# A change to a kernel

A Trainium2 kernel in Tile. Each change is traced through the code before it is run; then its result is given, and at the end why.

## The inputs

From the reference program:

~~~python
D_MODEL = 1024
BATCH = 1
SEQ = 256
DEPTH = 2
N_HEADS = 8
KV_HEADS = 2
GROUP = N_HEADS // KV_HEADS
HEAD_DIM = 64
Q_DIM = N_HEADS * HEAD_DIM
KV_DIM = KV_HEADS * HEAD_DIM
WINDOW = 128
BLOCK = 128
NUM_BUCKETS = 32
MAX_DISTANCE = 128
CONV_DIM = 512
CONV_WIDTH = 31
N_BRANCHES = 2
GATE_DIM = N_BRANCHES * D_MODEL
IN_DIM = Q_DIM + 2 * KV_DIM + 2 * CONV_DIM + GATE_DIM
D_FF = 2816
PLE_DIM = 256
NEG_INF = -1e9
kernel_name = "hybrid_gated_swa_conformer_encoder"
_drawn_inputs = setup_inputs
def setup_inputs(seed: int = 0) -> dict:
    key = jax.random.key(seed)
    ks = jax.random.split(key, 26)
    f32 = jnp.float32
    def w(k, shape, fan_in):
        return jax.random.normal(k, shape, f32) * (fan_in ** -0.5)
    def gain(k, shape):
        return 1.0 + 0.02 * jax.random.normal(k, shape, f32)
    L, D = DEPTH, D_MODEL
    return {
        "x": jax.random.normal(ks[0], (BATCH, SEQ, D), f32),
        "p": jax.random.normal(ks[1], (DEPTH, BATCH, SEQ, PLE_DIM), f32),
        "rel_bias": 0.1 * jax.random.normal(ks[2], (NUM_BUCKETS, N_HEADS), f32),
        "norm_ffn1": gain(ks[3], (L, D)),
        "w_ffn1_in": w(ks[4], (L, D, 2 * D_FF), D),
        "w_ffn1_out": w(ks[5], (L, D_FF, D), D_FF),
        "norm_mix": gain(ks[6], (L, D)),
        "w_in": w(ks[7], (L, D, IN_DIM), D),
        "q_norm": gain(ks[8], (L, HEAD_DIM)),
        "k_norm": gain(ks[9], (L, HEAD_DIM)),
        "sink": 0.5 * jax.random.normal(ks[10], (L, N_HEADS), f32),
        "conv_w": w(ks[11], (L, CONV_WIDTH, CONV_DIM), CONV_WIDTH),
        "conv_b": 0.02 * jax.random.normal(ks[12], (L, CONV_DIM), f32),
        "conv_ln_g": gain(ks[13], (L, CONV_DIM)),
        "conv_ln_b": 0.02 * jax.random.normal(ks[14], (L, CONV_DIM), f32),
        "w_attn_out": w(ks[15], (L, Q_DIM, D), Q_DIM),
        "w_conv_out": w(ks[16], (L, CONV_DIM, D), CONV_DIM),
        "w_o": w(ks[17], (L, D, D), D),
        "norm_ffn2": gain(ks[18], (L, D)),
        "w_ffn2_in": w(ks[19], (L, D, 2 * D_FF), D),
        "w_ffn2_out": w(ks[20], (L, D_FF, D), D_FF),
        "norm_pe": gain(ks[21], (L, D)),
        "w_pe_gate": w(ks[22], (L, D, D), D),
        "w_pe_proj": w(ks[23], (L, PLE_DIM, D), PLE_DIM),
    }
def setup_inputs(seed=0):
    import zlib
    import numpy as np
    out = dict(_drawn_inputs(seed))
    spreads = {}
    factors = {'rel_bias': 8.0,
     'norm_ffn1': 5.686,
     'norm_mix': 6.101,
     'q_norm': 8.0,
     'k_norm': 8.0,
     'sink': 8.0,
     'conv_b': 14.215,
     'conv_ln_g': 18.909,
     'conv_ln_b': 24.563,
     'norm_ffn2': 6.232,
     'norm_pe': 64.0}
    for name, (base, spread) in spreads.items():
        noise = np.random.default_rng([zlib.crc32(name.encode()), seed]).standard_normal(out[name].shape)
        drawn = base * np.exp(spread * noise) if base else spread * noise
        out[name] = __import__('jax').numpy.asarray(drawn.astype(out[name].dtype))
    for name, factor in factors.items():
        out[name] = (out[name] * factor).astype(out[name].dtype)
    return out
~~~

## The kernel

This version passes the check below.

~~~python
import math
from contextlib import ExitStack
import concourse.bass as bass
import concourse.tile as tile
from concourse import mybir
from concourse.masks import make_identity
from concourse._compat import with_exitstack
F32 = mybir.dt.float32
F32R = mybir.dt.float32r
AF = mybir.ActivationFunctionType
ALU = mybir.AluOpType
AX = mybir.AxisListType
P = 128
T = 256
D = 1024
KD = D // P
L = 2
FF = 2816
KF = FF // P
HD = 64
QD = 512
CD = 512
KC = CD // P
TAPS = 31
PAD = TAPS // 2
GROUP = 4
NH = 8
PLE = 256
NREL = 512
NEG = -1e9
LOOK = 6
RAW_BUFS = 4
BACKGROUND = 800
WEIGHTS_LAG = 100
ATTN = 7
W_BUFS = 7
class Weights:
    def __init__(self, tc, raw_pool, w_pool):
        self.tc, self.nc = tc, tc.nc
        self.raw_pool, self.w_pool = raw_pool, w_pool
        self.units, self.specs = [], []
        self.raw, self.ready, self.held, self.hooks = {}, {}, {}, []
        self.next_load = self.next_prep = self.next_get = 0
        self.rest, self.pin, self.lag = 0, None, 0
    def unit(self, k, n, sources):
        self.units.append((k, n, sources))
        return len(self.units) - 1
    def spec(self, k, n, pieces):
        self.specs.append((k, n, pieces, False))
    def raw_spec(self, unit, k, c0, n):
        self.specs.append((k, n, [(unit, 0, c0, 0, n)], True))
    def limit(self):
        held = [p[0] for s in self.specs[self.next_get : self.next_prep] if s[3] for p in s[2]]
        return min(held) + RAW_BUFS - 1 if held else len(self.units) - 1
    def load_upto(self, u):
        while self.next_load <= min(u, self.limit(), len(self.units) - 1):
            k, n, sources = self.units[self.next_load]
            t = self.raw_pool.tile([P, KD * 256], F32, name="raw", tag="raw")
            v = t[:, : k * n].rearrange("p (k n) -> p k n", n=n)
            for place, src in sources:
                self.nc.sync.dma_start(place(v), src)
            self.raw[self.next_load] = v
            self.next_load += 1
    def prep_upto(self, i):
        nc = self.nc
        while self.next_prep <= min(i, len(self.specs) - 1):
            k, n, pieces, as_is = self.specs[self.next_prep]
            for u, *_ in pieces:
                self.load_upto(u + RAW_BUFS - 2)
                if u >= self.next_load:
                    return
            if as_is:
                ((u, k0, s0, _, w),) = pieces
                self.ready[self.next_prep] = self.raw[u][:, k0 : k0 + k, s0 : s0 + w]
                self.next_prep += 1
                continue
            hi = self.w_pool.tile([P, KD * P], F32R, name="w_hi")
            lo = self.w_pool.tile([P, KD * P], F32R, name="w_lo")
            hv = hi[:, : k * n].rearrange("p (k n) -> p k n", n=n)
            lv = lo[:, : k * n].rearrange("p (k n) -> p k n", n=n)
            for u, k0, s0, d0, w in pieces:
                src = self.raw[u][:, k0 : k0 + k, s0 : s0 + w]
                parts = (
                    nc.scalar.copy(out=hv[:, :, d0 : d0 + w], in_=src),
                    nc.vector.tensor_tensor(
                        out=lv[:, :, d0 : d0 + w],
                        in0=src,
                        in1=hv[:, :, d0 : d0 + w].bitcast(F32),
                        op=ALU.subtract,
                    ),
                )
                if self.pin:
                    for ins in parts:
                        self.pin(ins)
                    self.pin = None
            self.ready[self.next_prep] = (hv, lv)
            self.next_prep += 1
    def later(self, n, fn):
        self.hooks.append((self.next_get + n - 1, fn))
    def finish(self):
        for _, fn in self.hooks:
            fn()
        self.hooks = []
    def get(self):
        i = self.next_get
        due = [fn for at, fn in self.hooks if at <= i]
        self.hooks = [h for h in self.hooks if h[0] > i]
        for fn in due:
            fn()
        p0 = self.tc.cur_priority
        self.tc.cur_priority = p0 + self.lag
        self.prep_upto(i + LOOK - self.rest)
        self.tc.cur_priority = p0
        self.next_get += 1
        return self.ready.pop(i)
@with_exitstack
def encoder_kernel(ctx: ExitStack, tc: tile.TileContext, a: dict, out: bass.AP):
    nc = tc.nc
    PS = bass.MemoryType.PSUM
    const = ctx.enter_context(tc.tile_pool(name="const", bufs=1))
    raw_pool = ctx.enter_context(tc.tile_pool(name="raw_pool", bufs=RAW_BUFS))
    w_pool = ctx.enter_context(tc.tile_pool(name="w_pool", bufs=W_BUFS))
    gap0 = ctx.enter_context(tc.tile_pool(name="gap0", bufs=1))
    xp = ctx.enter_context(tc.tile_pool(name="xp", bufs=1))
    tmp = ctx.enter_context(tc.tile_pool(name="tmp", bufs=2))
    gap1 = ctx.enter_context(tc.tile_pool(name="gap1", bufs=1))
    for gap in (gap0, gap1):
        nc.gpsimd.memset(gap.tile([P, 16], F32, name="gap"), 0.0)
    dram = ctx.enter_context(tc.tile_pool(name="dram", bufs=1, space=bass.MemoryType.DRAM))
    mmp = ctx.enter_context(tc.tile_pool(name="mmp", bufs=4, space=PS))
    atp = ctx.enter_context(tc.tile_pool(name="atp", bufs=2, space=PS))
    def mm_tile(name):
        return mmp.tile([P, 512], F32, name=name, tag="mm")
    def at_tile(name):
        return atp.tile([P, 1024], F32, name=name, tag="at")
    ident = const.tile([P, P], F32, name="ident")
    make_identity(nc, ident)
    x_ld = raw_pool.tile([P, 2, D], F32, name="x_ld", tag="raw")
    xv = a["x"][0].rearrange("(t p) d -> p t d", p=P)
    for i in range(4):
        s = slice(i * 256, (i + 1) * 256)
        nc.sync.dma_start(x_ld[:, :, s], xv[:, :, s])
    col = {}
    par = const.tile([P, 96], F32, name="par")
    def load_params(tile_, rows, load):
        r0 = 0
        for name in rows:
            if name in ("q_norm", "k_norm"):
                for hf in range(2):
                    load(tile_[r0 : r0 + L, hf * HD : (hf + 1) * HD], a[name])
                r0 += L
                continue
            n = a[name].shape[1] // P
            load(tile_[r0 : r0 + L * n, :], a[name].rearrange("l (k p) -> (l k) p", p=P))
            r0 += L * n
    def place_params(tile_, rows, c0):
        r0 = 0
        for name in rows:
            n = 1 if name in ("q_norm", "k_norm") else a[name].shape[1] // P
            col[name] = (c0 + r0, n)
            r0 += L * n
        ps = at_tile("ps_par")
        nc.tensor.transpose(ps[:, :r0], tile_[:r0, :], ident[:r0, :r0])
        nc.scalar.copy(out=par[:, c0 : c0 + r0], in_=ps[:, :r0])
        return c0 + r0
    rows_first = const.tile([L * KD, P], F32, name="rows_first")
    load_params(rows_first, ("norm_ffn1",), nc.scalar.dma_start)
    ws = Weights(tc, raw_pool, w_pool)
    def whole(v):
        return v
    def cols_unit(w, k, c0, n):
        return ws.unit(k, n, [(whole, w[: k * P, c0 : c0 + n].rearrange("(k p) n -> p k n", p=P))])
    def ffn_specs(w_in, w_out, quick=False):
        for j in range(KF // 2):
            if quick and j == 0:
                for c in range(2):
                    for c0 in (0, FF):
                        u = cols_unit(w_in, KD, c0 + c * P, P)
                        ws.spec(KD, P, [(u, 0, 0, 0, P)])
                continue
            ug = cols_unit(w_in, KD, j * 256, 256)
            uu = cols_unit(w_in, KD, FF + j * 256, 256)
            for c in range(2):
                ws.spec(KD, P, [(ug, 0, c * P, 0, P)])
                ws.spec(KD, P, [(uu, 0, c * P, 0, P)])
        for f in range(KD // 2):
            us = [
                ws.unit(n, 256, [(whole, w_out[k0 * P : (k0 + n) * P, f * 256 : (f + 1) * 256].rearrange("(k p) n -> p k n", p=P))])
                for k0, n in KGROUPS
            ]
            for c in range(2):
                for u, (_, n) in zip(us, KGROUPS):
                    ws.spec(n, P, [(u, 0, c * P, 0, P)])
    KGROUPS = [(0, 8), (8, 7), (15, 7)]
    def mix_specs(l):
        w = a["w_in"][l]
        c0 = QD + 2 * P
        def conv_specs(j, n):
            uv = cols_unit(w, KD, c0 + j * P, n * P)
            ug = cols_unit(w, KD, c0 + CD + j * P, n * P)
            for c in range(n):
                ws.spec(KD, P, [(uv, 0, c * P, 0, P)])
                ws.spec(KD, P, [(ug, 0, c * P, 0, P)])
        conv_specs(0, 2)
        ukv = cols_unit(w, KD, QD, 256)
        for i in range(2):
            ws.spec(KC, 256, [(ukv, i * KC, 0, 0, 256)])
        for i in range(2):
            uq = cols_unit(w[i * KC * P : (i + 1) * KC * P], KC, 0, QD)
            for k in range(0, KC, 2):
                ws.spec(2, QD, [(uq, k, 0, 0, QD)])
        conv_specs(2, 2)
        g0 = QD + 2 * P + 2 * CD
        for j in range(8):
            u = cols_unit(w, KD, g0 + j * 256, 256)
            for c in range(2):
                ws.spec(KD, P, [(u, 0, c * P, 0, P)])
        w = a["w_attn_out"][l]
        for j in range(2):
            src = w[:, j * 512 : (j + 1) * 512].rearrange("(v c p) n -> v p c n", v=2, p=HD)
            u = ws.unit(KC, 512, [
                (lambda v: v[0:HD], src[0]),
                (lambda v: v[HD : 2 * HD], src[1]),
            ])
            for c in range(2):
                ws.raw_spec(u, KC, c * 256, 256)
        w = a["w_conv_out"][l]
        for j in range(2):
            u = cols_unit(w, KC, j * 512, 512)
            for c in range(2):
                ws.raw_spec(u, KC, c * 256, 256)
        w = a["w_o"][l]
        for j in range(4):
            u = cols_unit(w, KD, j * 256, 256)
            for c in range(2):
                ws.spec(KD, P, [(u, 0, c * P, 0, P)])
    def pe_specs(l):
        up = cols_unit(a["w_pe_proj"][l], 2, 0, 1024)
        for c in range(2):
            ws.spec(2, 512, [(up, 0, c * 512, 0, 512)])
        for j in range(4):
            u = cols_unit(a["w_pe_gate"][l], KD, j * 256, 256)
            for c in range(2):
                ws.spec(KD, P, [(u, 0, c * P, 0, P)])
    for l in range(L):
        ffn_specs(a["w_ffn1_in"][l], a["w_ffn1_out"][l], quick=l == 0)
        mix_specs(l)
        ffn_specs(a["w_ffn2_in"][l], a["w_ffn2_out"][l])
        pe_specs(l)
    ones_d = const.tile([P, P], F32, name="ones_d")
    nc.gpsimd.memset(ones_d, 1.0 / D)
    eps6 = const.tile([P, 1], F32, name="eps6")
    nc.gpsimd.memset(eps6, 1e-6)
    eps5 = const.tile([P, 1], F32, name="eps5")
    nc.gpsimd.memset(eps5, 1e-5)
    def pcol(name, l, k):
        c0, n = col[name]
        return par[:, c0 + l * n + k : c0 + l * n + k + 1]
    def mm3(ps, w, x, first=True, last=True, k0=0, x_k0=0, n_k=None, cols=slice(0, P)):
        (wh, wl), (xh, xl) = w, x
        n_k = wh.shape[1] if n_k is None else n_k
        for k in range(n_k):
            kx = x_k0 + k
            f, e = first and k == 0, last and k == n_k - 1
            nc.tensor.matmul(ps, wh[:, k0 + k, cols], xh[:, kx, :], start=f, stop=False)
            nc.tensor.matmul(ps, wh[:, k0 + k, cols], xl[:, kx, :], start=False, stop=False)
            nc.tensor.matmul(ps, wl[:, k0 + k, cols], xh[:, kx, :], start=False, stop=e)
    def pair(name, x, fresh):
        if not fresh:
            ps = mm_tile(name).rearrange("p (c t) -> p c t", c=2)
            return ps, [lambda c=c: mm3(ps[:, c, :], ws.get(), x) for c in range(2)]
        ps = at_tile(name).rearrange("p (c t) -> p c t", c=2)[:, :, :T]
        w = []
        def start(c):
            w.append(ws.get())
            mm3(ps[:, c, :], w[c], x, last=False, n_k=KD - 1)
        def end():
            start(1)
            for c in range(2):
                mm3(ps[:, c, :], w[c], x, first=False, k0=KD - 1, x_k0=KD - 1, n_k=1)
        return ps, [lambda: start(0), end]
    x32 = xp.tile([P, KD, T], F32, name="x32", tag="x32")
    def new_x(tag, name):
        return (
            xp.tile([P, KD, T], F32R, name=name + "h", tag=tag + "h"),
            xp.tile([P, KD, T], F32R, name=name + "l", tag=tag + "l"),
        )
    pending = []
    def flush():
        while pending and gate.ready:
            pending.pop(0)()
    def flush_urgent():
        with tc.high_priority(offset=300):
            flush()
    def group(products, evac):
        for i, fn in enumerate(products):
            fn()
            if i == 0:
                flush()
        pending.append(evac)
    def rsqrt_of(ps, eps, name, **kw):
        sd = tmp.tile([P, T], F32, name="sd", bufs=1)
        nc.scalar.activation(out=sd, in_=ps, func=AF.Sqrt, bias=eps)
        r = tmp.tile([P, T], F32, name=name, **kw)
        nc.vector.reciprocal(out=r, in_=sd)
        return r
    def newton(r, v, n):
        t = tmp.tile([P, n], F32, name="nwt", tag=f"nwt{n}")
        nc.gpsimd.tensor_tensor(out=t, in0=r, in1=r, op=ALU.mult)
        nc.gpsimd.tensor_tensor(out=t, in0=t, in1=v, op=ALU.mult)
        nc.gpsimd.tensor_scalar(out=t, in0=t, scalar1=-0.5, scalar2=1.5, op0=ALU.mult, op1=ALU.add)
        nc.gpsimd.tensor_tensor(out=r, in0=r, in1=t, op=ALU.mult)
    def table(func):
        tc.keep_in_program_order(nc.scalar.preload_act_table(func))
    class gate:
        ready = True
    class Stat:
        def __init__(self):
            self.acc = None
        def add(self, src):
            if self.acc is None:
                self.acc = tmp.tile([P, T], F32, name="sq_acc", bufs=1)
                nc.scalar.activation(out=self.acc, in_=src, func=AF.Square)
                return
            sq = tmp.tile([P, T], F32, name="sq")
            nc.scalar.activation(out=sq, in_=src, func=AF.Square)
            nc.gpsimd.tensor_tensor(out=self.acc, in0=self.acc, in1=sq, op=ALU.add)
        def finish(self, after, tokens=False):
            gate.ready = False
            ws.later(after, lambda: self.done(tokens))
            return self
        def done(self, tokens):
            ps = mm_tile("ps_stat")
            nc.tensor.matmul(ps[:, :T], ones_d, self.acc, start=True, stop=True)
            if tokens:
                for t in range(2):
                    nc.tensor.matmul(
                        ps[:, T + 2 * t : T + 2 * t + 2], self.acc[:, t * P : (t + 1) * P], ones_d[:, 0:2],
                        start=True, stop=True,
                    )
            gate.ready = True
            self.r = rsqrt_of(ps[:, :T], eps6, "r_x", bufs=1)
            if tokens:
                m = ps[:, T : T + 4]
                sd = tmp.tile([P, 4], F32, name="sd_tok")
                nc.scalar.activation(out=sd, in_=m, func=AF.Sqrt, bias=eps6)
                self.r_tok = tmp.tile([P, 4], F32, name="r_tok")
                nc.vector.reciprocal(out=self.r_tok, in_=sd)
                self.eps_tok = tmp.tile([P, 4], F32, name="eps_tok")
                nc.vector.tensor_scalar(
                    out=self.eps_tok, in0=m, scalar1=1e-6, scalar2=1e-6, op0=ALU.add, op1=ALU.mult
                )
    def emit_x(k, gain, xn, stat):
        src = x32[:, k, :]
        nc.scalar.activation(out=xn[0][:, k, :], in_=src, func=AF.Copy, scale=gain)
        nc.vector.scalar_tensor_tensor(
            out=xn[1][:, k, :], in0=src, scalar=gain, in1=xn[0][:, k, :].bitcast(F32),
            op0=ALU.mult, op1=ALU.subtract,
        )
        stat.add(src)
    def bcast(r, n):
        return r.unsqueeze(1).broadcast_to([P, n, T])
    def split(dst, src, c=None):
        hi, lo = dst
        nc.scalar.copy(out=hi, in_=src)
        nc.vector.tensor_tensor(out=lo, in0=src, in1=hi.bitcast(F32), op=ALU.subtract)
    x_cur = new_x("xa", "x0")
    stat = Stat()
    with tc.manual_schedule(engines={mybir.EngineType.Activation, mybir.EngineType.DVE}):
        n_par = place_params(rows_first, ("norm_ffn1",), 0)
        xT = {}
        def keep_x(k):
            copy = nc.scalar.copy if k % 2 else nc.vector.tensor_copy
            copy(out=x32[:, k, :], in_=xT[k])
        for k in range(KD):
            xT[k] = (mm_tile if 2 <= k < 6 else at_tile)("ps_xt")[:, :T]
            for t in range(2):
                nc.tensor.transpose(xT[k][:, t * P : (t + 1) * P], x_ld[:, t, k * P : (k + 1) * P], ident)
            gain = pcol("norm_ffn1", 0, k)
            xh, xl = (x[:, k, :] for x in x_cur)
            nc.scalar.activation(out=xh, in_=xT[k], func=AF.Copy, scale=gain)
            nc.vector.scalar_tensor_tensor(
                out=xl, in0=xT[k], scalar=gain, in1=xh.bitcast(F32), op0=ALU.mult, op1=ALU.subtract
            )
            if k >= 2:
                keep_x(k - 2)
        ws.prep_upto(0)
        keep_x(KD - 2)
        keep_x(KD - 1)
        ws.prep_upto(1)
        for k in range(KD):
            stat.add(x32[:, k, :])
    r_cur = stat.finish(5)
    late = {}
    rows_late = ("norm_mix", "norm_ffn2", "norm_pe", "conv_b", "conv_ln_g", "conv_ln_b", "q_norm", "k_norm")
    def late_loads(hp):
        def load(dst, src):
            tc.keep_in_program_order(nc.sync.dma_start(dst, src))
        rows = hp.tile([80, P], F32, name="rows_late")
        load_params(rows, rows_late, load)
        cw_ld = hp.tile([TAPS * KC, L, P], F32, name="cw_ld")
        for l in range(L):
            load(cw_ld[:, l, :], a["conv_w"][l].rearrange("t (c p) -> (t c) p", p=P))
        onehot = hp.tile([33, NREL], F32, name="onehot")
        load(onehot, a["onehot"])
        rb = const.tile([33, NH], F32, name="rb")
        nc.gpsimd.memset(rb[32:33, :], NEG)
        load(rb[0:32, :], a["rel_bias"])
        sink = const.tile([P, L * NH], F32, name="sink")
        load(sink, a["sink"].rearrange("l h -> (l h)").partition_broadcast(P))
        late["sink"] = sink
        late["ld"] = rows, cw_ld, onehot, rb
    def late_params():
        place_params(late["ld"][0], rows_late, n_par)
    def late_tables(hp):
        rows, cw_ld, onehot, rb = late.pop("ld")
        cw = const.tile([P, L, TAPS, KC], F32, name="cw")
        for l in range(L):
            ps = at_tile("ps_cw")
            nc.tensor.transpose(ps[:, : TAPS * KC], cw_ld[:, l, :], ident[: TAPS * KC, : TAPS * KC])
            nc.scalar.copy(out=cw[:, l].rearrange("p t c -> p (t c)"), in_=ps[:, : TAPS * KC])
        late["cw"] = cw
        kg = const.tile([P, L], F32, name="kg")
        cq, ck = col["q_norm"][0], col["k_norm"][0]
        nc.vector.scalar_tensor_tensor(
            out=kg, in0=par[:, cq : cq + L], scalar=HD ** -0.5, in1=par[:, ck : ck + L], op0=ALU.mult, op1=ALU.mult
        )
        late["kg"] = kg
        ps = at_tile("ps_rb")
        nc.tensor.matmul(ps[:NH, :NREL], rb, onehot, start=True, stop=True)
        tb = hp.tile([NH, NREL], F32, name="tb")
        nc.vector.tensor_copy(tb, ps[:NH, :NREL])
        late["tb"] = tb
    def late_write():
        tb_d = dram.tile([NH, NREL], F32, name="tb_d")
        tc.keep_in_program_order(nc.sync.dma_start(tb_d, late.pop("tb")))
        late["tb_d"] = tb_d
    def late_bias():
        bias = const.tile([P, NH, 3 * P], F32, name="bias")
        base = late.pop("tb_d")[:, :]
        skew = bass.AP(base.tensor, base.offset, [[1, P], [NREL, NH], [1, 3 * P]])
        tc.keep_in_program_order(nc.sync.dma_start(bias, skew))
        late["bias"] = bias
    def ffn(hp, l, x_in, stat_in, gain_name, xn, stat, hooks):
        h = (
            hp.tile([P, KF, T], F32R, name="h_hi"),
            hp.tile([P, KF, T], F32R, name="h_lo"),
        )
        def gate_up(j):
            ps, products = pair("ps_gu", x_in, j == 0)
            def evac():
                gu = tmp.tile([P, 2, T], F32, name="gu")
                nc.vector.tensor_tensor(
                    out=gu, in0=ps, in1=bcast(stat_in.r, 2), op=ALU.mult
                )
                sg = tmp.tile([P, T], F32, name="sg")
                nc.scalar.activation(out=sg, in_=gu[:, 0, :], func=AF.Silu)
                hh = tmp.tile([P, T], F32, name="hh")
                nc.vector.tensor_tensor(out=hh, in0=sg, in1=gu[:, 1, :], op=ALU.mult)
                split((h[0][:, j, :], h[1][:, j, :]), hh)
            group(products, evac)
        def down(f):
            ps = mm_tile("ps_fo")
            def evac():
                nc.vector.scalar_tensor_tensor(
                    out=x32[:, f, :], in0=ps[:, :T], scalar=0.5, in1=x32[:, f, :], op0=ALU.mult, op1=ALU.add
                )
                emit_x(f, pcol(gain_name, l, f), xn, stat)
            group(
                [
                    lambda i=i, k0=k0: mm3(ps[:, :T], ws.get(), h, first=i == 0, last=i == 2, x_k0=k0)
                    for i, (k0, n) in enumerate(KGROUPS)
                ],
                evac,
            )
        for j in range(KF):
            if j in hooks:
                hooks[j]()
            gate_up(j)
        for f in range(KD):
            down(f)
        flush_urgent()
    def mix(l, u, st, xn, stat):
        cw, kg, bias, sink = (late[n] for n in ("cw", "kg", "bias", "sink"))
        with tc.tile_pool(name="mix_pool", bufs=1) as mp:
            nc.gpsimd.memset(mp.tile([P, 8], F32, name="gap"), 0.0)
            cpad = mp.tile([P, KC, T + 2 * PAD], F32, name="cpad", tag="cpad")
            nc.gpsimd.memset(cpad[:, :, 0:PAD], 0.0)
            nc.gpsimd.memset(cpad[:, :, PAD + T :], 0.0)
            y = mp.tile([P, KC, T], F32, name="y")
            background = tc.cur_priority + BACKGROUND
            ws.lag = WEIGHTS_LAG
            def tap(i, t):
                src = cpad[:, i, t : t + T]
                w = cw[:, l, t, i : i + 1]
                if t == 0:
                    nc.vector.tensor_scalar(
                        out=y[:, i, :], in0=src, scalar1=w, scalar2=pcol("conv_b", l, i), op0=ALU.mult, op1=ALU.add
                    )
                else:
                    nc.vector.scalar_tensor_tensor(
                        out=y[:, i, :], in0=src, scalar=w, in1=y[:, i, :], op0=ALU.mult, op1=ALU.add
                    )
            def conv_in(i):
                ps, products = pair("ps_c", u, i == 0)
                def evac():
                    cc = tmp.tile([P, 2, T], F32, name="gu")
                    nc.vector.tensor_tensor(
                        out=cc, in0=ps, in1=bcast(st.r, 2), op=ALU.mult
                    )
                    sg = tmp.tile([P, T], F32, name="sg")
                    nc.scalar.activation(out=sg, in_=cc[:, 1, :], func=AF.Sigmoid)
                    nc.vector.tensor_tensor(out=cpad[:, i, PAD : PAD + T], in0=sg, in1=cc[:, 0, :], op=ALU.mult)
                    p0 = tc.cur_priority
                    for t in range(TAPS):
                        tc.cur_priority = background + KC * t + i
                        tap(i, t)
                    tc.cur_priority = p0
                group(products, evac)
            for i in range(2):
                conv_in(i)
            vt = mp.tile([P, 2, P], F32, name="vt")
            kn = mp.tile([P, 2, P], F32, name="kn")
            kT = mp.tile([P, T], F32, name="kT")
            def head_norms(ps, heads):
                n = 2 * heads
                ms = tmp.tile([P, n], F32, name="ms", tag=f"ms{n}", bufs=1)
                r = tmp.tile([P, n], F32, name="rh", tag=f"rh{n}", bufs=1)
                for t in range(2):
                    for h in range(heads):
                        junk = tmp.tile([P, HD], F32, name="junk")
                        nc.scalar.activation(
                            out=junk, in_=ps[:, t, h * HD : (h + 1) * HD], func=AF.Square, scale=HD ** -0.5,
                            accum_out=ms[:, t * heads + h : t * heads + h + 1],
                        )
                for t in range(2):
                    s = slice(t * heads, (t + 1) * heads)
                    nc.gpsimd.tensor_scalar(
                        out=ms[:, s], in0=ms[:, s], scalar1=st.eps_tok[:, 2 * t : 2 * t + 1], scalar2=None, op0=ALU.add
                    )
                nc.scalar.activation(out=r, in_=ms, func=AF.Sqrt)
                nc.vector.reciprocal(out=r, in_=r)
                newton(r, ms, n)
                return r
            def keys_values():
                ps = at_tile("ps_kv").rearrange("p (t n) -> p t n", t=2)
                def half(i):
                    wh, wl = ws.get()
                    for t in range(2):
                        ts = slice(t * P, (t + 1) * P)
                        for k in range(KC):
                            kx = i * KC + k
                            o_ = ps[:, t, 0 : 2 * P]
                            nc.tensor.matmul(o_, u[0][:, kx, ts], wh[:, k, :], start=kx == 0, stop=False)
                            nc.tensor.matmul(o_, u[0][:, kx, ts], wl[:, k, :], start=False, stop=False)
                            nc.tensor.matmul(o_, u[1][:, kx, ts], wh[:, k, :], start=False, stop=kx == KD - 1)
                def evac():
                    for t in range(2):
                        nc.scalar.activation(
                            out=vt[:, t, :], in_=ps[:, t, P : 2 * P], func=AF.Copy,
                            scale=st.r_tok[:, 2 * t : 2 * t + 1],
                        )
                    rk = head_norms(ps, 2)
                    for t in range(2):
                        for h in range(2):
                            s = slice(h * HD, (h + 1) * HD)
                            nc.scalar.activation(
                                out=kn[:, t, s], in_=ps[:, t, s], func=AF.Copy,
                                scale=rk[:, 2 * t + h : 2 * t + h + 1],
                            )
                    ws.later(5, turn)
                def turn():
                    pt = mm_tile("ps_kt")
                    for t in range(2):
                        nc.tensor.transpose(pt[:, t * P : (t + 1) * P], kn[:, t, :], ident)
                    nc.scalar.activation(out=kT, in_=pt[:, :T], func=AF.Copy, scale=kg[:, l : l + 1])
                group([lambda i=i: half(i) for i in range(2)], evac)
            keys_values()
            qn = mp.tile([P, 2, GROUP, 2, HD], F32, name="qn", tag="sqq")
            qT = mp.tile([P, GROUP, T], F32, name="qT")
            def queries():
                ps = at_tile("ps_q").rearrange("p (t n) -> p t n", t=2)
                def part(i):
                    wh, wl = ws.get()
                    for t in range(2):
                        ts = slice(t * P, (t + 1) * P)
                        for k in range(2):
                            kx = 2 * i + k
                            o_ = ps[:, t, :]
                            nc.tensor.matmul(o_, u[0][:, kx, ts], wh[:, k, :], start=kx == 0, stop=False)
                            nc.tensor.matmul(o_, u[0][:, kx, ts], wl[:, k, :], start=False, stop=False)
                            nc.tensor.matmul(o_, u[1][:, kx, ts], wh[:, k, :], start=False, stop=kx == KD - 1)
                def evac():
                    rq = head_norms(ps, NH)
                    for t in range(2):
                        for h in range(NH):
                            nc.scalar.activation(
                                out=qn[:, t, h % GROUP, h // GROUP, :], in_=ps[:, t, h * HD : (h + 1) * HD],
                                func=AF.Copy, scale=rq[:, t * NH + h : t * NH + h + 1],
                            )
                    ws.later(4, turn)
                def turn():
                    pt = at_tile("ps_qt").rearrange("p (c t) -> p c t", c=GROUP)
                    for c in range(GROUP):
                        for t in range(2):
                            nc.tensor.transpose(
                                pt[:, c, t * P : (t + 1) * P], qn[:, t, c].rearrange("p v d -> p (v d)"), ident
                            )
                    for c in range(0, GROUP, 2):
                        nc.scalar.copy(
                            out=qT[:, c : c + 2, :].rearrange("p c (t q) -> p (c t) q", q=P),
                            in_=pt[:, c : c + 2, :].rearrange("p c (t q) -> p (c t) q", q=P)[:, :, ::-1],
                        )
                group([lambda i=i: part(i) for i in range(4)], evac)
            queries()
            o = mp.tile([P, GROUP, T], F32, name="o")
            sc = {}
            o_ps = {}
            def scores(qb, v):
                ps = at_tile("ps_s").rearrange("p (c k) -> p c k", c=GROUP)
                s = mp.tile([P, GROUP, T], F32, name="s", tag="s", bufs=2)
                for c in range(GROUP):
                    nc.tensor.matmul(
                        ps[:, c, :],
                        qT[v * HD : (v + 1) * HD, c, qb * P : (qb + 1) * P],
                        kT[v * HD : (v + 1) * HD, :],
                        start=True, stop=True,
                    )
                off = P - qb * P
                nm = tmp.tile([P, GROUP], F32, name="nm")
                for c in range(GROUP):
                    hd = l * NH + v * GROUP + c
                    nc.vector.tensor_tensor_reduce(
                        out=s[:, c, :], in0=ps[:, c, :], in1=bias[:, v * GROUP + c, off : off + T],
                        scale=1.0, scalar=sink[:, hd : hd + 1], op0=ALU.add, op1=ALU.max,
                        accum_out=nm[:, c : c + 1],
                    )
                nc.gpsimd.tensor_scalar(out=nm, in0=nm, scalar1=-1.0, scalar2=None, op0=ALU.mult)
                den = tmp.tile([P, GROUP], F32, name="den")
                for c in range(GROUP):
                    nc.scalar.activation(
                        out=s[:, c, :], in_=s[:, c, :], func=AF.Exp, bias=nm[:, c : c + 1],
                        accum_out=den[:, c : c + 1],
                    )
                hs = slice(l * NH + v * GROUP, l * NH + (v + 1) * GROUP)
                es = tmp.tile([P, GROUP], F32, name="es")
                nc.gpsimd.tensor_tensor(out=es, in0=nm, in1=sink[:, hs], op=ALU.add)
                nc.scalar.activation(out=es, in_=es, func=AF.Exp)
                nc.gpsimd.tensor_tensor(out=den, in0=den, in1=es, op=ALU.add)
                nc.vector.reciprocal(out=den, in_=den)
                for c in range(GROUP):
                    nc.scalar.activation(out=s[:, c, :], in_=s[:, c, :], func=AF.Copy, scale=den[:, c : c + 1])
                sc[qb, v] = s
            def attend(qb, v):
                s = sc.pop((qb, v))
                ps = at_tile("ps_pt").rearrange("p (b c q) -> p b c q", b=2, c=GROUP)
                for b in range(2):
                    for c in range(GROUP):
                        nc.tensor.transpose(ps[:, b, c, :], s[:, c, b * P : (b + 1) * P], ident)
                pT = mp.tile([P, 2, GROUP * P], F32, name="pTs", tag="pTs", bufs=2)
                nc.scalar.copy(out=pT, in_=ps.rearrange("p b c q -> p b (c q)"))
                sc[qb, v] = pT
            def gather(qb, v):
                pT = sc.pop((qb, v))
                if v == 0:
                    o_ps[qb] = mm_tile("ps_o")
                for b in range(2):
                    nc.tensor.matmul(
                        o_ps[qb][v * HD : (v + 1) * HD, :],
                        vt[:, b, v * HD : (v + 1) * HD], pT[:, b, :],
                        start=b == 0, stop=b == 1,
                    )
                if v == 1:
                    ov = o_ps.pop(qb).rearrange("p (c q) -> p c q", c=GROUP)
                    nc.scalar.copy(out=o[:, :, qb * P : (qb + 1) * P], in_=ov[:, :, ::-1])
            for at, fn in (
                (0, lambda: scores(0, 0)), (1, lambda: scores(0, 1)),
                (3, lambda: attend(0, 0)), (4, lambda: scores(1, 0)), (5, lambda: attend(0, 1)),
                (5, lambda: gather(0, 0)), (6, lambda: scores(1, 1)), (7, lambda: gather(0, 1)),
                (8, lambda: attend(1, 0)), (10, lambda: attend(1, 1)), (10, lambda: gather(1, 0)),
                (12, lambda: gather(1, 1)),
            ):
                ws.later(at + ATTN, fn)
            for i in range(2, KC):
                conv_in(i)
            g = mp.tile([P, 2 * KD, T], F32, name="g")
            def gates(i):
                ps, products = pair("ps_g", u, False)
                def evac():
                    nc.vector.tensor_tensor(out=g[:, i : i + 2, :], in0=ps, in1=bcast(st.r, 2), op=ALU.mult)
                group(products, evac)
            def squash(i):
                gs = g[:, i : i + 4, :]
                tc.keep_in_program_order(nc.scalar.activation(out=gs, in_=gs, func=AF.Sigmoid))
            for i in range(0, 2 * KD, 2):
                gates(i)
                if i == 12:
                    for k in (0, 4, 8):
                        squash(k)
            def products(ps, x):
                w = ws.get()
                for c in range(2):
                    for k in range(KC):
                        nc.tensor.matmul(
                            ps[:, c * T : (c + 1) * T], w[:, k, c * P : (c + 1) * P], x[:, k, :],
                            start=k == 0, stop=k == KC - 1,
                        )
            def attn_out(f):
                ps = mm_tile("ps_ao")
                def evac():
                    gs = g[:, f : f + 2, :]
                    nc.vector.tensor_tensor(out=gs, in0=ps.rearrange("p (c t) -> p c t", c=2), in1=gs, op=ALU.mult)
                group([lambda: products(ps, o)], evac)
            yn = mp.tile([P, 2, CD], F32, name="yn", tag="sqq")
            def ln_by_token():
                mv = tmp.tile([P, 2, 2], F32, name="mv")
                ps = []
                for t in range(2):
                    ps.append(mm_tile("ps_yt"))
                    for i in range(KC):
                        nc.tensor.transpose(ps[t][:, i * P : (i + 1) * P], y[:, i, t * P : (t + 1) * P], ident)
                    six = tmp.tile([P, 6], F32, name="six")
                    nc.vector.bn_stats(out=six, in_=ps[t])
                    nc.vector.bn_aggr(out=mv[:, t, :], in_=six)
                rs = tmp.tile([P, 2], F32, name="rs")
                nc.scalar.activation(out=rs, in_=mv[:, :, 1], func=AF.Sqrt, bias=eps5)
                nc.vector.reciprocal(out=rs, in_=rs)
                table(AF.Silu)
                for t in range(2):
                    nc.vector.tensor_scalar(
                        out=yn[:, t, :], in0=ps[t], scalar1=mv[:, t, 0:1], scalar2=rs[:, t : t + 1],
                        op0=ALU.subtract, op1=ALU.mult,
                    )
            def ln_by_channel():
                for i in range(0, KC, 2):
                    ps = mm_tile("ps_yc").rearrange("p (f t) -> p f t", f=2)
                    for f in range(2):
                        for t in range(2):
                            nc.tensor.transpose(
                                ps[:, f, t * P : (t + 1) * P], yn[:, t, (i + f) * P : (i + f + 1) * P], ident
                            )
                    for f in range(2):
                        nc.scalar.activation(
                            out=y[:, i + f, :], in_=ps[:, f, :], func=AF.Silu,
                            scale=pcol("conv_ln_g", l, i + f), bias=pcol("conv_ln_b", l, i + f),
                        )
            for i in range(KC):
                if i == 1:
                    ln_by_token()
                if i == 3:
                    ln_by_channel()
                attn_out(2 * i)
                if i == 0:
                    squash(12)
            ym = [
                (
                    mp.tile([P, KC, T], F32R, name=f"ym_h{i}", tag="s", bufs=2),
                    mp.tile([P, KC, T], F32R, name=f"ym_l{i}", tag="pTs", bufs=2),
                )
                for i in range(2)
            ]
            def conv_out(f):
                ps = mm_tile("ps_co")
                def evac():
                    gs = g[:, KD + f : KD + f + 2, :]
                    nc.vector.tensor_tensor(out=gs, in0=ps.rearrange("p (c t) -> p c t", c=2), in1=gs, op=ALU.mult)
                    nc.vector.tensor_tensor(out=gs, in0=gs, in1=g[:, f : f + 2, :], op=ALU.add)
                    yh, yl = ym[f // KC]
                    split((yh[:, f % KC : f % KC + 2, :], yl[:, f % KC : f % KC + 2, :]), gs)
                group([lambda: products(ps, y)], evac)
            for f in range(0, KD, 2):
                conv_out(f)
            flush()
            def mix_out(f, n):
                ps = at_tile("ps_wo").rearrange("p (c t) -> p c t", c=2)[:, :, :T] if n == 2 else None
                ps = [mm_tile("ps_wo")[:, :T]] if n == 1 else [ps[:, c, :] for c in range(2)]
                def evac():
                    for c in range(n):
                        k = f + c
                        nc.vector.tensor_tensor(out=x32[:, k, :], in0=ps[c], in1=x32[:, k, :], op=ALU.add)
                        emit_x(k, pcol("norm_ffn2", l, k), xn, stat)
                def some(c, w, k0, k1):
                    for i in range(2):
                        a0, a1 = max(k0, i * KC), min(k1, (i + 1) * KC)
                        if a0 < a1:
                            mm3(ps[c], w, ym[i], first=a0 == 0, last=a1 == KD, k0=a0, x_k0=a0 - i * KC, n_k=a1 - a0)
                def all_():
                    if n == 1:
                        return some(0, ws.get(), 0, KD)
                    w = []
                    for c in range(2):
                        w.append(ws.get())
                        some(c, w[c], 0, KD - 2)
                    for c in range(2):
                        some(c, w[c], KD - 2, KD)
                group([all_], evac)
            ws.lag = 0
            mix_out(0, 2)
            for f in range(2, KD):
                mix_out(f, 1)
            flush_urgent()
    def embed(l, x_in, st, xn, stat):
        pw = [ws.get(), ws.get()]
        pl = late["pT"]
        pe = [None, None]
        def project(i):
            pe[i] = at_tile("ps_pp").rearrange("p (f t) -> p f t", t=T)
            for f in range(4):
                mm3(pe[i][:, f, :], pw[i], pl, cols=slice(f * P, (f + 1) * P))
        def one(f):
            ps = mm_tile("ps_pe")
            def evac():
                sg = tmp.tile([P, T], F32, name="sg")
                nc.vector.tensor_tensor(out=sg, in0=ps[:, :T], in1=st.r, op=ALU.mult)
                nc.scalar.activation(out=sg, in_=sg, func=AF.Sigmoid)
                hh = tmp.tile([P, T], F32, name="hh")
                nc.vector.tensor_tensor(out=hh, in0=pe[f // 4][:, f % 4, :], in1=sg, op=ALU.mult)
                nc.vector.tensor_tensor(out=x32[:, f, :], in0=hh, in1=x32[:, f, :], op=ALU.add)
                if xn is not None:
                    emit_x(f, pcol("norm_ffn1", l + 1, f), xn, stat)
                elif f < KD - 1:
                    ws.later(2, lambda: put(f))
            group([lambda: mm3(ps[:, :T], ws.get(), x_in)], evac)
        def put(f):
            po = mm_tile("ps_out")
            for t in range(2):
                nc.tensor.transpose(po[:, t * P : (t + 1) * P], x32[:, f, t * P : (t + 1) * P], ident)
            ot = tmp.tile([P, 2, P], F32, name="ot", tag="hh")
            nc.scalar.copy(out=ot, in_=po[:, :T].rearrange("p (t q) -> p t q", t=2))
            nc.sync.dma_start(out[0].rearrange("(t p) d -> p t d", p=P)[:, :, f * P : (f + 1) * P], ot)
        project(0)
        for f in range(KD):
            if f == 3:
                project(1)
            ws.rest = 1 if f == KD - 1 else 0
            one(f)
        flush_urgent()
        ws.rest, ws.pin = 0, tc.keep_in_program_order
        if xn is None:
            ws.finish()
            put(KD - 1)
    def embed_load(l):
        p_ld = tmp.tile([P, 2, PLE], F32, name="p_ld", tag="gu")
        tc.keep_in_program_order(nc.sync.dma_start(p_ld, a["p"][l, 0].rearrange("(t p) e -> p t e", p=P)))
        late["p_ld"] = p_ld
    def embed_input(hp):
        p_ld = late.pop("p_ld")
        pT = (hp.tile([P, 2, T], F32R, name="pT_h"), hp.tile([P, 2, T], F32R, name="pT_l"))
        ps = mm_tile("ps_pt")
        for e in range(2):
            for t in range(2):
                nc.tensor.transpose(
                    ps[:, e * T + t * P : e * T + (t + 1) * P], p_ld[:, t, e * P : (e + 1) * P], ident
                )
        split(pT, ps.rearrange("p (e t) -> p e t", e=2))
        late["pT"] = pT
    st = r_cur
    for l in range(L):
        with tc.tile_pool(name="ffn1_pool", bufs=1) as hp:
            hooks = {1: lambda: late_loads(hp), 5: late_params, 6: lambda: late_tables(hp), 8: late_write, 12: late_bias} if l == 0 else {}
            xn, stat = new_x("xa", f"xm{l}"), Stat()
            ffn(hp, l, x_cur, st, "norm_mix", xn, stat, hooks)
        x_cur, st = xn, stat.finish(3, tokens=True)
        xn, stat = new_x("xa", f"xf{l}"), Stat()
        mix(l, x_cur, st, xn, stat)
        x_cur, st = xn, stat.finish(3)
        with tc.tile_pool(name="ffn2_pool", bufs=1) as hp:
            xe = (hp.tile([P, KD, T], F32R, name="xe_h"), hp.tile([P, KD, T], F32R, name="xe_l"))
            stat = Stat()
            ffn(hp, l, x_cur, st, "norm_pe", xe, stat, {0: lambda: embed_load(l), 4: lambda: embed_input(hp)})
            x_cur, st = xe, stat.finish(4)
            xn, stat = (new_x("xa", f"xn{l}") if l + 1 < L else None), Stat()
            embed(l, x_cur, st, xn, stat)
            x_cur, st = xn, stat.finish(3)
def rel_onehot():
    import numpy as np
    rel = np.arange(NREL) - 255
    n = np.abs(rel)
    nf = np.maximum(n, 1).astype(np.float32)
    large = 8 + (np.log(nf / np.float32(8)) / np.float32(math.log(16)) * np.float32(8)).astype(np.int32)
    bucket = np.where(rel > 0, 16, 0) + np.where(n < 8, n, np.minimum(large, 15))
    m = np.zeros((33, NREL), np.float32)
    m[np.where(n <= 128, bucket, 32), np.arange(NREL)] = 1.0
    return m
_INS = [
    "x", "p", "rel_bias", "norm_ffn1", "w_ffn1_in", "w_ffn1_out", "norm_mix", "w_in", "q_norm", "k_norm",
    "sink", "conv_w", "conv_b", "conv_ln_g", "conv_ln_b", "w_attn_out", "w_conv_out", "w_o",
    "norm_ffn2", "w_ffn2_in", "w_ffn2_out", "norm_pe", "w_pe_gate", "w_pe_proj",
]
def kernel(**inputs):
    import numpy as np
    import concourse.bacc as bacc
    from concourse.bass_utils import run_bass_kernel_spmd as run
    nc = bacc.Bacc("TRN2", target_bir_lowering=False, num_devices=1)
    arrays, args = {}, {}
    for name in _INS + ["onehot"]:
        v = rel_onehot() if name == "onehot" else np.ascontiguousarray(inputs[name])
        arrays[f"in_{name}_dram"] = v
        args[name] = nc.dram_tensor(f"in_{name}_dram", v.shape, mybir.dt.from_np(v.dtype), kind="ExternalInput").ap()
    out = nc.dram_tensor("out_0_dram", (1, T, D), F32, kind="ExternalOutput").ap()
    with tile.TileContext(nc, schedule_with_timeline_sim=True) as tc:
        encoder_kernel(tc, args, out)
    r = run(nc, [arrays], core_ids=[0])
    return r.results[0]["out_0_dram"]
~~~

## The check

Each version is built for the chip and then run in the instruction-level simulator with its race detector on. The run must end, and the outputs must be finite and agree with the reference within bounds. A version can fail by a data race, a semaphore race, a deadlock, NaN or inf, wrong values, a read of memory that it has not written, or a refusal by the build. The simulator fills memory that was never written with NaN and refuses most reads of bytes that still belong to an earlier tile. Tile gives a tile its slot at its first write; tiles of one tag take their slots in the order in which the code first writes them, while other ready work may be reordered; a deadlock over slots is found when the kernel is built. The race detector takes semaphore waits and drains, with what follows from them, as order. Queue order serves between TensorE's matmuls and transposes, except in the row-tile case below; on another engine it does not order a compute instruction's write after an earlier compute instruction's read, whatever the distance. It also counts as data races, when nothing orders them, two engines on one PSUM bank and 32-partition quadrant, reads included; two matmuls from different row tiles of one tiling mode into one bank and quadrant; and two Pool instructions in which different Q7 cores both read or both write the same 16 partitions, the cores being counted from each operand's start partition. A wait on an engine's compute instruction covers its earlier compute instructions. Most reads of SBUF or PSUM bytes last written under another tensor's name are refused, padding included.

## Change 1, to the kernel above

~~~diff
--- before.py
+++ after.py
@@ -211,10 +211,12 @@
                 ws.spec(2, QD, [(uq, k, 0, 0, QD)])
         conv_specs(2, 2)
         g0 = QD + 2 * P + 2 * CD
-        for j in range(8):
-            u = cols_unit(w, KD, g0 + j * 256, 256)
+        def gate_specs(j):
+            u = cols_unit(a["w_in"][l], KD, g0 + j * 256, 256)
             for c in range(2):
                 ws.spec(KD, P, [(u, 0, c * P, 0, P)])
+        for j in range(6):
+            gate_specs(j)
         w = a["w_attn_out"][l]
         for j in range(2):
             src = w[:, j * 512 : (j + 1) * 512].rearrange("(v c p) n -> v p c n", v=2, p=HD)
@@ -224,6 +226,8 @@
             ])
             for c in range(2):
                 ws.raw_spec(u, KC, c * 256, 256)
+        gate_specs(6)
+        gate_specs(7)
         w = a["w_conv_out"][l]
         for j in range(2):
             u = cols_unit(w, KC, j * 512, 512)
@@ -692,11 +696,10 @@
             def squash(i):
                 gs = g[:, i : i + 4, :]
                 tc.keep_in_program_order(nc.scalar.activation(out=gs, in_=gs, func=AF.Sigmoid))
-            for i in range(0, 2 * KD, 2):
+            for i in range(0, 2 * KD - 4, 2):
                 gates(i)
-                if i == 12:
-                    for k in (0, 4, 8):
-                        squash(k)
+            for k in (0, 4):
+                squash(k)
             def products(ps, x):
                 w = ws.get()
                 for c in range(2):
@@ -745,13 +748,14 @@
                             scale=pcol("conv_ln_g", l, i + f), bias=pcol("conv_ln_b", l, i + f),
                         )
             for i in range(KC):
-                if i == 1:
-                    ln_by_token()
-                if i == 3:
-                    ln_by_channel()
                 attn_out(2 * i)
                 if i == 0:
-                    squash(12)
+                    squash(8)
+            ln_by_token()
+            gates(2 * KD - 4)
+            ln_by_channel()
+            gates(2 * KD - 2)
+            squash(12)
             ym = [
                 (
                     mp.tile([P, KC, T], F32R, name=f"ym_h{i}", tag="s", bufs=2),
~~~

### Trace

1. Diff by hunk.
 - `mix_specs`: the gate unit and spec pairs become `gate_specs(j)`. Six are queued before the attention output weights, and `gate_specs(6)` and `(7)` come after them. Touches the raw and w_hi/w_lo slot order.
 - Gate loop: `gates(i)` now runs for i = 0..10, followed by `squash(0)` and `squash(4)`. Touches `g` and tag "mm".
 - Output part: four `attn_out` calls run with `squash(8)` after the first. Then come `ln_by_token`, `gates(12)`, `ln_by_channel`, `gates(14)` and `squash(12)`. Touches `g`, `o`, `y`, `yn` and tag "mm".

2. Do specs and gets still match?
 - Queued after the second `conv_specs`: 12 gate, 4 raw attention, 4 gate, 4 raw conv, 8 w_o.
 - Consumed: six `gates` take 12, four `attn_out` take 4, `gates(12)` and `gates(14)` take 4, four `conv_out` take 4, then `mix_out` takes 8.
 - Every get receives the form it unpacks: a single view in `products`, a pair in `mm3`. `gate_specs` reads `a["w_in"][l]`, so rebinding `w` to `w_attn_out` does not reach it. The sequence matches.

3. Can the raw ring stall on the interleaving?
 - Call the units A0, A1, G6, G7, C0, C1. `limit()` while A0 is held gives A0+3 = G7. Preparing G6 and G7 needs only units up to G7, which are loaded.
 - C0 is A0+4, so its preparation stops until A0's two specs have been taken. It resumes at A1's gets, well before C0 is needed.
 - When C0 is held the limit is C0+3, which covers W0 = C0+2. In w_pool at most seven converted specs are ahead or in use, against `W_BUFS = 7`. No cycle appears.

4. The attention work is not called directly. It hangs on get counts through `ws.later(at + ATTN, fn)`, and those counts were not changed. Let q be `next_get` when the hooks are registered, just after `queries()`.
 - `later` stores `self.next_get + n - 1`, so a hook fires at get index q + at + 6.
 - `conv_in(2)` and `conv_in(3)` use gets q to q+3.
 - Before the change, eight `gates` used q+4 to q+19, and `attn_out(0)` took q+20.
 - After it, six `gates` use q+4 to q+15, and `attn_out(0)` takes q+16, `attn_out(2)` q+17, `attn_out(4)` q+18, `attn_out(6)` q+19.

5. Which hooks have fired by get q+16?
 - First trips: `scores(0, 0)` at q+6 and `scores(0, 1)` at q+7.
 - Middle: `gather(0, 1)` at q+13, which writes `o[:, :, 0:128]`.
 - Late: `attend(1, 1)` and `gather(1, 0)` at q+16, which run at the start of that get.
 - Last: `gather(1, 1)` at q+18.
 - The copy into `o` stands under `if v == 1:`, so `o[:, :, 128:256]` is written only by `gather(1, 1)`, at the start of get q+18.

6. Is anything else writing `o` for those columns before `attn_out(0)` reads it?
 - `products(ps, o)` calls `ws.get()` at q+16 and at once emits `nc.tensor.matmul(..., x[:, k, :], ...)` with x = `o`. Each moving operand covers all 256 columns for k = 0..3.
 - The only writer of `o` is `nc.scalar.copy(out=o[:, :, qb * P : (qb + 1) * P], ...)`. The qb = 1 copy comes two gets later.
 - Tile takes dependencies from what has already been traced. The later copy therefore becomes a write after these reads, and no wait makes the matmul follow it.
 - `attn_out(0)` and `attn_out(2)` both read columns 128 to 255 with no contents written under `o`. In layer 0 these bytes are either never written or left by the closed `ffn1_pool`.
 - This is followed to a failure: a read before any write, on every schedule.

7. Does each squash follow the evacuation that fills its range? `group` runs the first product, flushes older evacs, then appends its own.
 - After `gates(10)` the flushed evacs reach i = 8, so g[0..9] is written. `squash(0)` and `squash(4)` read 0..7: covered.
 - `attn_out(0)` flushes the evac of `gates(10)`, filling 10 and 11. `squash(8)` reads 8..11: covered.
 - The attn_out evacs multiply g[0..7] after their sigmoids: covered.
 - `gates(14)` flushes the evac of `gates(12)`, filling 12 and 13, and leaves its own pending. `squash(12)` follows at once and reads `g[:, 12:16]`, so chunks 14 and 15 are still unwritten.
 - The pending evac comes out only after the first product of `conv_out(0)`. It puts gate values without a sigmoid over those chunks. This is a second read of unwritten bytes, later than step 6.

8. PSUM slots with four "mm" buffers.
 - `gather(1, 0)` holds `ps_o` from q+16 to q+18. Alongside it live the tiles of `attn_out(0)` and `attn_out(2)`, and the older ones are evacuated at each flush.
 - At `ln_by_token` the live tiles are attn_out(6) and two `ps_yt`. The fourth slot goes to `gates(12)`, whose first product precedes the flush that frees attn_out(6). The slot it needs was held by `attn_out(4)`, already evacuated. No cycle over slots.

9. `yn` shares tag "sqq" with `qn`. The transposes of `qn` come from the `turn` hook, registered at the query evac and due long before `ln_by_token`. The conv taps that fill `y` are traced with the evacs of `conv_in`, all before it, so priority changes do not remove that dependency. `ln_by_channel` now has `gates(12)` in front of it, and its writes to `y` still precede `conv_out`. Nothing fails here.

10. Weighing. The build should complete, since unwritten operands create no cycle and all operands are legal. First met is the TensorE read of `o[:, :, 128:256]` in layer 0's `attn_out(0)`, certain on every schedule. `squash(12)` over g[14..15] comes next, also certain. Ungated sigmoid values would be wrong numbers, but only past both reads. The forecast is a refused read of memory not written under its tile's name.

Verdict before the run: it reads memory that it has not written, or goes out of bounds (chance of passing: 2 in 100).

### Result

The version read memory that it had not written, or went out of bounds.

~~~text
RuntimeError: Attempt to read data for sbuf tensor o_2830 (id: 355) accessed memory that's potentially conflicting with
  - h_hi_208 (line 450, id: 36)
~~~

## Trying a fix

Steps 5 and 6 found this: `o_2830` is `o`, and its unwritten half still belongs to `h_hi_208`, the closed layer-0 FFN tile. `gather(1, 1)` must be due at q+16, so its count becomes 10. Step 7's slip needs a `flush()` before `squash(12)`.

~~~diff
--- before.py
+++ after.py
@@ -683,5 +683,5 @@
                 (5, lambda: gather(0, 0)), (6, lambda: scores(1, 1)), (7, lambda: gather(0, 1)),
                 (8, lambda: attend(1, 0)), (10, lambda: attend(1, 1)), (10, lambda: gather(1, 0)),
-                (12, lambda: gather(1, 1)),
+                (10, lambda: gather(1, 1)),
             ):
                 ws.later(at + ATTN, fn)
@@ -756,4 +756,5 @@
             ln_by_channel()
             gates(2 * KD - 2)
+            flush()
             squash(12)
             ym = [
~~~

With count 10 the hook is due at q + 10 + 6, in list order after `attend(1, 1)` and `gather(1, 0)`, before the first `products(ps, o)` matmul. The scores keep their distance from the `qT` turn. The flush writes chunks 14 and 15 before their sigmoid. At q+16 three "mm" tiles are live: `gates(10)`, `ps_o`, `ps_ao`. The remaining risk is a slot or raw-ring stall in the new order, which the recounted units do not show. Chance of passing: 88 in 100.

The patched version passed the check.

The run confirms that both hunks together give a passing version; it was not run on a chip. The `gather(1, 1)` hunk cures the read of `o`, and the `flush()` hunk cures by the code the early `squash(12)`, though no run tested either hunk alone. The change is kept whole. Given up are the gets that stood between `attend(1, 1)`, `gather(1, 1)` and `attn_out(0)`.

## Why change 1 failed

The deciding rule is in the printed `later` and `get`: a hook runs at a fixed get count, not at the call that needs its tile, and Tile makes a read wait for a write only if the read is traced after it. Before the change eight `gates` stood in front, so `attn_out(0)` took q+20, two gets after the last gather. Likewise `group` leaves the newest evac pending, and `squash(12)` stood after the product of `attn_out(0)` that flushed it. A chip would be harmed: the matmuls would use stale bytes as attention output (not run).

The trace in hindsight. The forecast was right. Steps 4 to 6 decided it, and the message confirms that `o` was read over `h_hi` bytes. Step 3 has two false clauses. The first is "its preparation stops until A0's two specs have been taken". C0's first spec has index q+24 and `LOOK` is 6, so its preparation is first tried at get q+18, after both A0 specs are gone; only its load is held back. The second is "at most seven converted specs are ahead or in use": in `mix_out(0, 2)` the get at q+29 prepares up to q+35 while `w[0]` from q+28 still has products to come, which makes eight. The eighth tile only waits for those products, which do not depend on it, and the original kernel does the same. The conclusion of no stall is unaffected, and the patched version, which keeps the changed spec order, built and passed. Step 7's second fault, `squash(12)` ahead of the pending evac of `gates(14)`, agrees with the code, but no message tested it.

To carry over. When a change adds, removes or moves calls that consume `ws.get()`, recount the get index at which each `ws.later` hook fires, and check that every hook that writes a tile fires before the first instruction that reads what it writes; check pending evacs the same way.
